# A change to a kernel

A Trainium2 kernel in raw Bass. Each change is traced through the code before it is run; then its result is given, and at the end why.

## The inputs

From the reference program:

~~~python
D_MODEL = 1024
BATCH = 1
SEQ = 1024
DEPTH = 1
D_MIX = D_MODEL
ATT_HEADS = 8
HEAD_DIM = 64
D_ATT = ATT_HEADS * HEAD_DIM
D_CONV = D_MIX - D_ATT
DILATED_PATTERNS = ((128, 1), (512, 4), (2048, 16))
ROPE_THETA = 500000.0
ROT_DIM = HEAD_DIM // 4
CONV_WIDTH = 31
N_MEM = 256
XATT_HEADS = 4
XATT_HEAD_DIM = D_MODEL // XATT_HEADS
D_FF = 4 * D_MODEL
D_IN = 3 * D_ATT + 2 * D_CONV
EPS = 1e-6
NEG_INF = -1e30
GRID_W = 64
N_ATT_HEADS = 8
ATT_HEAD_DIM = 64
D_ATT_2 = N_ATT_HEADS * ATT_HEAD_DIM
WIN_H_MAX = 8
WIN_W = 16
Q_BLOCK_W = 16
KV_BLOCK_W = Q_BLOCK_W + WIN_W
N_COL_BLOCKS = GRID_W // Q_BLOCK_W
D_REC = D_MODEL
N_REC_BLOCKS = 16
REC_BLOCK = D_REC // N_REC_BLOCKS
CONV_W = 4
LRU_C = 8.0
N_DIR = 2
D_FF_2 = 4 * D_MODEL
D_IN_2 = 3 * D_ATT_2 + 2 * D_REC + 2 * D_MODEL
SPLITS = [int(v) for v in np.cumsum([D_ATT_2, D_ATT_2, D_ATT_2, D_REC, D_REC, D_MODEL])]
_drawn_inputs = setup_inputs
def setup_inputs(seed=0):
    out = dict(first_inputs(seed))
    for name, value in second_inputs(seed + 1).items():
        if name != "x":
            out[name + "_2"] = value
    return out
def setup_inputs(seed=0):
    import zlib
    import numpy as np
    out = dict(_drawn_inputs(seed))
    spreads = {}
    factors = {'norm_mix_g': 4.801,
     'conv_ln_g': 3.589,
     'conv_ln_b': 3.203,
     'norm_x_g': 8.0,
     'norm_mem_g': 8.0,
     'norm_mlp_g': 7.876,
     'rpb_2': 56.895,
     'b_rg_a_2': 28.092,
     'b_rg_i_2': 8.0}
    for name, (base, spread) in spreads.items():
        noise = np.random.default_rng([zlib.crc32(name.encode()), seed]).standard_normal(out[name].shape)
        drawn = base * np.exp(spread * noise) if base else spread * noise
        out[name] = __import__('jax').numpy.asarray(drawn.astype(out[name].dtype))
    for name, factor in factors.items():
        out[name] = (out[name] * factor).astype(out[name].dtype)
    return out
~~~

## The kernel

This version passes the check below. Parts that the changes do not touch are left out, as marked.

~~~python
from contextlib import ExitStack, contextmanager
import numpy as np
import concourse.bass as bass
from concourse import mybir
F32 = mybir.dt.float32
F32R = mybir.dt.float32r
ALU = mybir.AluOpType
ACT = mybir.ActivationFunctionType
AX = mybir.AxisListType
P = 128
SEQ = 1024
D = 1024
KB = D // P
TT = SEQ // P
HALF = 512
HEADS = 8
DH = 64
D_ATT = HEADS * DH
D_CONV = D - D_ATT
CONV_BLOCKS = D_CONV // P
TAPS = 31
MID = (TAPS - 1) // 2
N_MEM = 256
# ... lines 24 to 37 left out
PARAMS = {}
# ... lines 39 to 43 left out
    PARAMS[_name] = _at
    _at += _n
N_PARAMS = _at
B_Q, B_K, B_V, B_U, B_Y, B_GA, B_GR = 0, 4, 8, 12, 20, 28, 36
# ... lines 48 to 64 left out
    before = [0]
# ... lines 66 to 70 left out
    before = {t: t.count for t in per_turn}
# ... lines 72 to 80 left out
def build(nc, io):
    with ExitStack() as ctx:
# ... lines 83 to 86 left out
        def at(name, offset, shape, dtype=F32):
            return nc.alloc_sbuf_tensor_at(name, [P] + list(shape), dtype, offset=BASE + offset)
# ... lines 89 to 95 left out
        A_hi, A_lo = at("A_hi", o_a, [KB, SEQ], F32R), at("A_lo", o_a + 32768, [KB, SEQ], F32R)
        B_hi, B_lo = at("B_hi", o_b, [KB, SEQ], F32R), at("B_lo", o_b + 32768, [KB, SEQ], F32R)
        H = at("H", o_h, [KB, SEQ])
# ... lines 99 to 101 left out
        rstd = at("rstd", o_rstd, [SEQ])
        acc = at("acc", o_acc, [SEQ])
        T = [at(f"t{i}", o_t + i * KIB4, [SEQ]) for i in range(3)]
        par = at("par", o_const, [N_PARAMS])
        o = o_const + 4 * N_PARAMS + (-4 * N_PARAMS) % 32
        ident = at("ident", o, [P])
# ... lines 108 to 114 stand in the diff
        lru_c, lru_e, lru_s = small[:, 16:32], small[:, 32:48], small[:, 48:64]
        Q, K = at("Q", o_b, [4, SEQ]), at("K", o_b + 16384, [4, SEQ])
        V, O = at("V", o_b + 32768, [TT, D_ATT]), at("O", o_b + 49152, [TT, D_ATT])
        U = at("U", o_h, [CONV_BLOCKS, SEQ])
        cosT, sinT = at("cosT", o_h + 16384, [SEQ]), at("sinT", o_h + 20480, [SEQ])
        cacc = at("cacc", o_h + 28672, [SEQ])
        MK = at("MK", o_h + 16384, [MASK_W])
        P1 = [at(f"P1_{i}", o_a + i * KIB4, [SEQ]) for i in range(2)]
        PT1 = [at(f"PT1_{i}", o_a + (2 + i) * KIB4, [TT, P]) for i in range(2)]
        QZ1 = [at(f"QZ1_{i}", o_a + 32768 + 512 * i, [P]) for i in range(2)]
        XQ = at("XQ", o_a, [KB, SEQ])
        MH, ML = at("MH", o_a + 32768, [KB, N_MEM], F32R), at("ML", o_a + 40960, [KB, N_MEM], F32R)
        XKT = at("XKT", o_a + 49152, [KB, N_MEM])
        XV = at("XV", o_a + 57344, [2, D])
        MSQ = at("MSQ", o_a + 49152, [KB, N_MEM])
        macc, mstd = at("macc", o_a + 57344, [N_MEM]), at("mstd", o_a + 58368, [N_MEM])
        MT = at("MT", o_t, [KB, N_MEM])
        XP = [at(f"XP{i}", o_t + 1024 * i, [N_MEM]) for i in range(2)]
        XPT = [at(f"XPT{i}", o_a + 32768 + 8192 * i, [2, SEQ]) for i in range(2)]
        RU, RC = T[1], at("RU", o_h, [SEQ])
        R_ = [at(f"R{i}", o_h + KIB4 * (1 + i), [SEQ]) for i in range(2)]
        I_ = [at(f"I{i}", o_h + KIB4 * (3 + i), [SEQ]) for i in range(2)]
        Z_ = [at(f"Z{i}", o_h + KIB4 * (5 + i), [SEQ]) for i in range(2)]
# ... lines 138 to 145 left out
        psum = ctx.enter_context(nc.psum_tensor("psum", [P, 8 * HALF], F32))
        PJ = [psum[:, 1024 * s:1024 * s + 1024] for s in range(2)]
        PX = psum[:, 2048:4096]
        names = ("params raw0 raw1 w_split products free0 free1 x_in0 x_in1 "
# ... lines 150 to 163 left out
        S = {n: sem(n) for n in names}
        raw_in = [S["raw0"], S["raw1"]]
        free = [S["free0"], S["free1"]]
        def pcol(name, i=0):
            start = i + PARAMS[name]
            return par[:, bass.ds(start, 1)] if not isinstance(start, int) else par[:, start:start + 1]
        def block_of(t, k):
            return t[:, k, :] if isinstance(k, int) else t[:, bass.ds(k, 1), :].rearrange("p a b -> p (a b)")
# ... lines 172 to 177 left out
        def _(sp):
            sp.dma_start(par[:], io["params"]).then_inc(S["params"], 16)
            for t, n in ((ident, "ident"), (ones_d, "ones_d"), (ones_c, "ones_c"), (rot, "rot")):
                sp.dma_start(t[:], io[n]).then_inc(S["params"], 16)
            for i in range(2):
                sp.dma_start(H[:, 4 * i:4 * i + 4, :], io["x"][:, 4 * i:4 * i + 4, :]).then_inc(S[f"x_in{i}"], 16)
# ... lines 184 to 210 left out
            for m in range(KB):
                sp.wait_ge(S["y_ready"], m + 1)
                sp.dma_start(io["y"][:, m, :], H[:, m, :]).then_inc(S["y_out"], 16)
            sp.wait_ge(S["y_out"], 16 * KB)
        @block.gpsimd
        def _(pool):
            chain = Tally(pool, S["pool_chain"])
            pool.wait_ge(S["params"], 80)
            pool.memset(eps, EPS).then_inc(S["zeroed"], 1)
            def split(q, s):
# ... lines 221 to 227 stand in the diff
                if start == 0:
                    split(0, 0)
# ... lines 230 to 237 left out
            def stage_queries(stages, qt, staged, scores):
                with loop(pool, 0, 4, {chain: 0, staged: 16}) as m:
                    for t in range(TT):
                        for h in range(2):
# ... lines 242 to 250 stand in the diff
                    pool.wait_ge(scores, 16 * m + 16)
            splits(0, ROUNDS["qkv"] + 6)
            splits_ahead = ROUNDS["w_out"]
            pool.wait_ge(S["products"], 2 * (ROUNDS["qkv"] + 6))
            zero_stages(QZ1, None)
            pool.wait_ge(S["roped"], 8)
            stage_queries(QZ1, Q, Tally(pool, S["staged"]), S["scores"])
            splits(splits_ahead, ROUNDS["qkv2"] + 6)
            pool.wait_ge(S["r_lo"], KB)
            pool.wait_ge(S["b2_done"], 12)
            zero_stages(QZ2, None)
            stage_queries(QZ2, Q, Tally(pool, S["staged2"]), S["scores2"])
            splits(ROUNDS["att_out"], N_ROUNDS)
        @block.tensor
        def _(pe):
            T_products = S["products"]
            def job(q, s, x, kblocks=KB, order=None, ready=None, width=SEQ, turned=False):
                pe.wait_ge(S["w_split"], 2 * q + s + 1)
                if not (isinstance(q, int) and q == 0):
                    pe.wait_ge(free[s], q)
                hi, lo = x
                order = order or list(range(kblocks))
                if turned:
                    for r in range(width // P):
                        for k in order:
                            for i, (a, b) in enumerate(((hi, w_hi), (lo, w_hi), (hi, w_lo))):
                                last = pe.matmul(PJ[s][:, P * r:P * r + P], a[:, k, P * r:P * r + P], b[:, s, k, :],
# ... lines 278 to 280 left out
                step = min(width, HALF)
                for k in order:
                    if ready and ready[1][k] is not None:
                        pe.wait_ge(ready[0], ready[1][k])
                    for i, (w, b) in enumerate(((w_hi, hi), (w_hi, lo), (w_lo, hi))):
# ... lines 286 to 316 left out
            pe.wait_ge(S["params"], 80)
            rounds("glu", 4, A, stats=norm_stats(0), ready=norm_ready(0))
            with pe.Fori(0, 2) as mm:
                def turn(i):
                    g = 6 * mm + i
                    pe.wait_ge(free[i % 2], 3 * mm + (ROUNDS["qkv"] + i // 2 + 1))
                    if i % 3 == 0:
                        if i == 3:
                            pe.wait_ge(S["v_copied"], 2 * mm + 1)
# ... lines 326 to 340 left out
                pe.wait_ge(S["v_copied"], 2 * mm + 2)
            def attention(kt, v, stages, probs_buf, pt_buf, first, tiles, sems):
                staged, scores, masked, probs, probs_t, copied_t, pv, attended = (S[n] for n in sems)
                pb = parts_before(tiles)
                with pe.Fori(0, 4) as m:
# ... lines 346 to 356 left out
                    def turn(st):
                        t, h = st // 2, st % 2
                        pe.wait_ge(probs, 16 * m + (st + 1))
# ... lines 360 to 363 left out
                    def values(st):
                        t, h = st // 2, st % 2
                        pe.wait_ge(copied_t, pb[16] * m + pb[st + 1])
# ... lines 367 to 413 left out
            pe.matmul(PX[:, 1024:1024 + N_MEM], ones_d[:], macc[:], start=True, stop=True).then_inc(S["m_stat"], 1)
# ... lines 415 to 422 left out
            pe.wait_ge(free[0], ROUNDS["xo"])
            pe.wait_ge(free[1], ROUNDS["xo"])
            def x_score(i):
                h, t = i // TT, i % TT
                if i >= 2:
                    pe.wait_ge(S["x_exp"], i - 1)
# ... lines 429 to 432 left out
            def x_turn(i):
                pe.wait_ge(S["x_probs"], i + 1)
                if i >= 2:
                    pe.wait_ge(S["x_copied"], i - 1)
# ... lines 437 to 440 left out
            def x_values(g):
                h, c = g // 2, HALF * (g % 2)
                pe.wait_ge(S["x_copied"], 4 * g + 4)
# ... lines 444 to 473 left out
            def rec_round(m, slot, first=False):
# ... lines 475 to 481 left out
                for d in range(2):
                    for g in range(2):
                        if d or not first:
                            pe.wait_ge(S["r_sig"], 4 * m + (2 * d + g - 1))
                        for h in range(2):
                            last = pe.matmul(PX[:, 1024 * g + HALF * h:1024 * g + HALF * h + HALF],
                                             WG[slot][:, 2 * d + g, :], RU[:, HALF * h:HALF * h + HALF],
# ... lines 489 to 497 left out
            with pe.Fori(0, 2) as mm:
                def turn_v(i):
                    pe.wait_ge(S["b2_done"], 6 * mm + (i + 1))
                    if i == 3:
                        pe.wait_ge(S["v2_copied"], 2 * mm + 1)
                    for t in range(TT):
                        last = pe.transpose(PX[:, P * t:P * t + P], T[2][:, P * t:P * t + P], ident[:])
# ... lines 505 to 509 left out
                pe.wait_ge(S["v2_copied"], 2 * mm + 2)
            pe.wait_ge(S["b2_done"], 12)
            attention(K, V, QZ2, P2, PT2, NB_FIRST, NB_TILES,
                      ("staged2", "scores2", "masked2", "probs2", "probs_t2", "copied_t2", "pv2", "attended2"))
            turn_output(S["o2_turned"], S["o2_lo"], S["o2_hi"])
# ... lines 515 to 519 left out
            rounds("w_out2", 4, A, ready=(S["split_lo"], [k + 1 for k in range(KB)]))
            mlp("ff2", B, A, 4, 1)
            norm_stats(5)()
# ... lines 523 to 531 stand in the diff
                "lam_exp g_sig split_hi v2_copied probs2 copied_t2 o2_hi b2_done").split()}
            def evacuated(q, s):
                act.wait_ge(free[s], q + 1)
# ... lines 535 to 554 stand in the diff
                norm_block(0, m, "mix_g", A_hi)
            norm_std(0)
            act.wait_ge(S["norm_acc"], 8)
            act.wait_ge(S["norm_lo"], 8)
            act.dma_start(cosT[:], io["cos"]).then_inc(S["mask_in"], 16)
# ... lines 560 to 574 stand in the diff
            def soft_step(m, st, tiles, scale, probs_buf, pt_buf, sems):
                t, h = st // 2, st % 2
                masked, probs_t, pv = (S[n] for n in sems[:3])
# ... lines 578 to 584 stand in the diff
                pb = parts_before(tiles)
# ... lines 586 to 592 stand in the diff
                        soft_step(2 * mm + sub, st, [TT] * TT, DH ** -0.5, P1, PT1,
                                  ("masked", "probs_t", "pv", "probs", "copied_t"))
                store_conv(mm + 2, mm + 3)
            for c in range(CONV_BLOCKS):
# ... lines 597 to 615 stand in the diff
            act.dma_start(MT[:].rearrange("p a b -> p (a b)"), io["mem"]).then_inc(S["mem_in"], 16)
            per = {tallies["norm_hi"]: 2, tallies["norm_sq"]: 2}
            with loop(act, 0, 4, per) as i:
                for s in range(2):
                    evacuated(i + q0, s)
                    norm_block(1, 2 * i + s, "x_g", B_hi)
# ... lines 622 to 644 stand in the diff
                act.wait_ge(S["x_turned"], i + 1)
# ... lines 646 to 657 stand in the diff
                if i:
                    x_copy(i - 1)
                if i > 4 and i % 4 == 1:
# ... lines 661 to 663 left out
            with loop(act, 0, 4, per) as i:
                for s in range(2):
                    evacuated(i + ROUNDS["xo"], s)
                    norm_block(2, 2 * i + s, "mlp_g", A_hi)
            def mlp(name, u, n, gain, hi, layer):
                q0 = ROUNDS[name]
                norm_std(n)
# ... lines 671 to 678 stand in the diff
                        up(c, i, 1)
                per = {tallies["norm_sq"]: 2}
                if n == 2:
                    per[tallies["sq2"]] = 2
                if hi is not None:
                    per[tallies["norm_hi"]] = 2
                with loop(act, 0, 4, per) as i:
                    for s in range(2):
                        evacuated(i + (q0 + 8 * (FF_CHUNKS - 1) + 4), s)
                        norm_block(n + 1, 2 * i + s, gain, hi)
            mlp("ff", (B_hi, B_lo), 2, "ln1_g", A_hi, 0)
            act.wait_ge(S["norm_acc"], 32)
# ... lines 691 to 698 stand in the diff
            with loop(act, 0, KB, {tallies["r_biased"]: 1, tallies["r_y"]: 1, tallies["r_sig"]: 4, tallies["r_z"]: 4,
# ... lines 700 to 728 stand in the diff
                    gate(B_GR, m + ROUNDS["rec_out"], m)
                    evacuated(m + ROUNDS["rec_out"], 0)
# ... lines 731 to 751 stand in the diff
                act.dma_start(BE[h][:].rearrange("p a b -> p (a b)"), io["rel_bias"][h]).then_inc(S["bias_in"], 16)
            with loop(act, 0, 3, {tallies["probs2"]: 16, tallies["copied_t2"]: parts_before(NB_TILES)[16]}) as m:
# ... lines 754 to 757 left out
                    act.dma_start(BE[h][:].rearrange("p a b -> p (a b)"), io["rel_bias"][2 * m + (2 + h)]).then_inc(S["bias_in"], 16)
            for st in range(16):
# ... lines 760 to 766 stand in the diff
                for s in range(2):
                    m = 2 * i + s
                    fetch(m, s)
# ... lines 770 to 776 stand in the diff
            with loop(act, 0, 4, {tallies["norm_hi"]: 2, tallies["norm_sq"]: 2}) as i:
                for s in range(2):
                    evacuated(i + ROUNDS["w_out2"], s)
                    norm_block(4, 2 * i + s, "ln2_g", B_hi)
            mlp("ff2", (A_hi, A_lo), 4, None, None, 1)
            norm_std(5)
        @block.vector
        def _(dve):
# ... lines 785 to 789 left out
            def take(q, s, out, in1, op=ALU.mult):
                wait_job(dve, q, s)
                dve.tensor_tensor(out, PJ[s], in1, op).then_inc(free[s], 1)
            def norm_block(n, m, gain, hi=None, lo=None):
                if lo is not None:
                    scale = ln1_gain[:, bass.ds(m, 1)] if gain == "ln1_g" else pcol(gain, m)
                    dve.wait_ge(S["norm_hi"], m + (8 * n + 1))
                    tl["norm_lo"](dve.scalar_tensor_tensor(block_of(lo, m), block_of(H, m), scale,
                                                           f32(block_of(hi, m)), ALU.mult, ALU.subtract))
                if n == 3:
                    dve.wait_ge(S["sq2"], m + 1)
                    chain(dve.tensor_tensor(T[1][:], T[1][:], T[0][:], ALU.add))
                dve.wait_ge(S["norm_sq"], m + (8 * n + 1))
                tl["norm_acc"](dve.tensor_tensor(acc[:], acc[:], T[2][:], ALU.add))
            def norm_std(n):
                dve.wait_ge(S["std"], n + 1)
                chain(dve.reciprocal(rstd[:], rstd[:]))
            def tap(tile, order):
                j = ([MID] + [j for j in range(TAPS) if j != MID])[order]
                w = par[:, bass.ds(tile + (PARAMS["conv_w"] + CONV_BLOCKS * j), 1)]
                u = lambda a, b: U[:, bass.ds(tile, 1), a:b].rearrange("p a b -> p (a b)")
                sh = j - MID
                if order == 0:
                    chain(dve.tensor_scalar(cacc[:], u(0, SEQ), w, pcol("conv_b", tile), ALU.mult, ALU.add))
                    return
                a, b = max(0, -sh), min(SEQ, SEQ - sh)
                done = tl["conv_done"] if order == TAPS - 1 else chain
# ... lines 817 to 823 stand in the diff
            e_, r_, s_, q_ = (T[0][:, 16 * i:16 * i + 16] for i in range(4))
            chain(dve.tensor_scalar(r_, e_, 2.0, None, ALU.add))
            chain(dve.reciprocal(r_, r_))
            chain(dve.tensor_tensor(s_, e_, r_, ALU.mult))
            chain(dve.tensor_tensor(r_, s_, s_, ALU.mult))
            chain(dve.memset(q_, 1.0 / 19.0))
            for odd in (17, 15, 13, 11, 9, 7, 5, 3, 1):
                chain(dve.tensor_tensor(q_, q_, r_, ALU.mult))
                chain(dve.tensor_scalar(q_, q_, 1.0 / odd, None, ALU.add))
            chain(dve.tensor_tensor(q_, q_, s_, ALU.mult))
            lam = par[:, PARAMS["lam"]:PARAMS["lam"] + 16]
            chain(dve.tensor_scalar(r_, lam, -1.0, 0.0, ALU.mult, ALU.max))
            chain(dve.scalar_tensor_tensor(q_, q_, 2.0, r_, ALU.mult, ALU.add))
            chain(dve.tensor_scalar(lru_c, q_, 8.0, None, ALU.mult))
            chain(dve.tensor_scalar(lru_e, q_, -8.0, None, ALU.mult))
            tl["lam_ready"](dve.tensor_scalar(lru_s, q_, -16.0, None, ALU.mult))
            for m in range(KB):
                if m % 4 == 0:
                    dve.wait_ge(S[f"x_in{m // 4}"], 16)
                norm_block(0, m, "mix_g", A_hi, A_lo)
            norm_std(0)
            with loop(dve, 0, 4, {chain: 1}) as i:
                q = i + ROUNDS["glu"]
                take(q, 1, T[0][:], rstd[:])
                dve.wait_ge(S["gate"], i + 1)
                take(q, 0, T[0][:], rstd[:])
                dve.wait_ge(free[0], q + 1)
                chain(dve.tensor_tensor(block_of(U, i), T[0][:], T[1][:], ALU.mult))
            dve.wait_ge(S["mask_in"], 32)
            with loop(dve, 0, 2, {chain: 30 + 8, tl["roped"]: 4, tl["conv_done"]: 1}) as mm:
                def finish(i):
                    dve.wait_ge(S["turned"], 6 * mm + (i + 1))
                    if i % 3:
                        t, out = T[i % 2], block_of(K if i % 3 == 2 else Q, 2 * mm + i // 3)
                        chain(dve.tensor_tensor(T[2][:], PX[:, 1024:2048], sinT[:], ALU.mult))
                        chain(dve.tensor_tensor(t[:], t[:], cosT[:], ALU.mult))
                        tl["roped"](dve.tensor_tensor(out, t[:], T[2][:], ALU.add))
                at_tap = 0
                for i in range(6):
                    take(3 * mm + (ROUNDS["qkv"] + i // 2), i % 2, T[i % 2][:], rstd[:])
# ... lines 864 to 869 left out
                dve.wait_ge(S["conv_stored"], mm + 1)
            def soft_steps(m, first_tiles, tiles, scale, probs_buf, mask, sems, between=None):
# ... lines 872 to 874 left out
                def out(st):
# ... lines 876 to 878 left out
                    attended(dve.tensor_scalar(O[:, t, bass.ds(2 * DH * m + DH * h, DH)],
                                               PX[:, 1024 + HALF * h:1024 + HALF * h + DH], rinv[:, h:h + 1], None, ALU.mult))
                for st in range(16):
                    t, h = st // 2, st % 2
                    w = P * tiles[t]
# ... lines 884 to 890 stand in the diff
                    if between:
                        between(st)
# ... lines 893 to 896 left out
            with loop(dve, 0, 2, {chain: 64 + 30, tl["masked"]: 32, tl["attended"]: 32, tl["conv_done"]: 1}) as mm:
                for sub in range(2):
# ... lines 899 to 901 left out
                    soft_steps(2 * mm + sub, [0] * TT, [TT] * TT, DH ** -0.5, P1,
                               lambda t, h: MK[:, SEQ - P - P * t:2 * SEQ - P - P * t],
                               ("scores", "probs_t", "pv", "masked", "attended"), between)
                dve.wait_ge(S["conv_stored"], mm + 3)
            chain(dve.tensor_tensor(T[0][:], U[:, 0, :], U[:, 1, :], ALU.add))
            chain(dve.tensor_tensor(T[0][:], T[0][:], U[:, 2, :], ALU.add))
            tl["ln_sum"](dve.tensor_tensor(T[0][:], T[0][:], U[:, 3, :], ALU.add))
            dve.wait_ge(S["ln_mean"], 1)
            for c in range(CONV_BLOCKS):
                tl["ln_centred"](dve.tensor_tensor(U[:, c, :], U[:, c, :], PX[:, 0:SEQ], ALU.subtract))
            dve.wait_ge(S["ln_sq"], 2)
            tl["ln_added"](dve.tensor_tensor(T[0][:], T[1][:], T[2][:], ALU.add))
            for c in (2, 3):
                dve.wait_ge(S["ln_sq"], c + 1)
                tl["ln_added"](dve.tensor_tensor(T[0][:], T[0][:], T[1 + c % 2][:], ALU.add))
            for m in range(4):
                dve.wait_ge(S["o_hi"], m + 1)
                tl["o_lo"](dve.tensor_tensor(A_lo[:, m, :], PJ[m % 2], f32(A_hi[:, m, :]), ALU.subtract))
            dve.wait_ge(S["ln_std"], 1)
            chain(dve.reciprocal(acc[:], acc[:]))
            for c in range(CONV_BLOCKS):
                tl["ln_scaled"](dve.tensor_tensor(U[:, c, :], U[:, c, :], acc[:], ALU.mult))
            for c in range(CONV_BLOCKS):
                dve.wait_ge(S["ln_hi"], c + 1)
# ... lines 926 to 947 left out
            dve.wait_ge(S["m_sq"], 1)
            tl["m_acc"](dve.tensor_reduce(macc[:], MSQ[:].rearrange("p k t -> p t k"), AX.X, ALU.add))
            xq_round(1)
            dve.wait_ge(S["m_std"], 1)
# ... lines 952 to 955 left out
            dve.wait_ge(S["m_hi"], 1)
# ... lines 957 to 959 left out
            def x_norm(i):
                h = i % 2
                dve.wait_ge(S["x_exp"], i + 1)
                chain(dve.reciprocal(rinv[:, h:h + 1], rsum[:, h:h + 1]))
                tl["x_probs"](dve.tensor_scalar(XP[h][:], XP[h][:], rinv[:, h:h + 1], None, ALU.mult))
            def x_out(g):
                for f in range(2):
                    dve.wait_ge(S["x_hi"], 2 * g + f + 1)
# ... lines 968 to 980 left out
            def mlp(name, u, n, gain, hi, lo, layer):
                q0 = ROUNDS[name]
                norm_std(n)
                def up(c):
                    with loop(dve, 0, 4, {tl["u_lo"]: 2}) as i:
                        for s in range(2):
                            m = 2 * i + s
                            wait_job(dve, 8 * c + i + q0, s)
                            dve.scalar_tensor_tensor(T[s][:], PJ[s], 0.0, rstd[:], ALU.max, ALU.mult).then_inc(free[s], 1)
                            dve.wait_ge(S["u_sq"], 8 * c + m + (32 * layer + 1))
# ... lines 991 to 1005 left out
            with loop(dve, 0, KB, rec_per) as m:
                q = m + ROUNDS["rec_in"]
                take(q, 0, T[0][:], rstd[:])
                dve.wait_ge(S["r_biased"], m + 1)
# ... lines 1010 to 1018 left out
                dve.wait_ge(S["r_sig"], 4 * m + 4)
                for d in range(2):
                    chain(dve.tensor_tensor(I_[d][:], I_[d][:], RU[:], ALU.mult))
                for d in range(2):
                    dve.wait_ge(S["r_z"], 4 * m + (2 * d + 1))
                    tl["r_sq"](dve.scalar_tensor_tensor(Z_[d][:], T[2][:], 1.0, Z_[d][:], ALU.add, ALU.mult))
                for d in range(2):
                    dve.wait_ge(S["r_root"], 2 * m + (d + 1))
# ... lines 1027 to 1030 left out
                dve.wait_ge(S["r_y"], m + 1)
                tl["r_out"](dve.tensor_tensor(Z_[0][:], Z_[0][:], acc[:], ALU.mult))
                dve.wait_ge(S["r_hi"], m + 1)
                tl["r_lo"](dve.tensor_tensor(block_of(B_lo, m), Z_[0][:], f32(block_of(B_hi, m)), ALU.subtract))
            def gated_rec(i, first):
                for s in range(2):
                    q = 2 * i + (ROUNDS["rec_out"] + s)
                    take(q, 1, T[0][:], rstd[:])
                    dve.wait_ge(S["g_sig"], 2 * i + (s + 1))
# ... lines 1040 to 1045 left out
            dve.wait_ge(S["b2_free"], 1)
            with dve.Fori(0, 2) as mm:
                for i in range(6):
                    if i >= 2:
                        dve.wait_ge(S["b2_done"], 6 * mm + (i - 1))
                    take(3 * mm + (ROUNDS["qkv2"] + i // 2), i % 2, T[i % 2][:], rstd[:])
                dve.wait_ge(S["b2_done"], 6 * mm + 6)
# ... lines 1053 to 1066 left out
            for m in range(4):
                dve.wait_ge(S["o2_hi"], m + 1)
                tl["o2_lo"](dve.tensor_tensor(B_lo[:, m, :], PJ[m % 2], f32(B_hi[:, m, :]), ALU.subtract))
            with loop(dve, 0, 4, {tl["att_sum"]: 2}) as i:
                for s in range(2):
                    q = 2 * i + (ROUNDS["att_out"] + s)
                    take(q, 1, T[0][:], rstd[:])
                    dve.wait_ge(S["g_sig"], 2 * i + (KB + s + 1))
                    take(q, 0, T[0][:], T[0][:])
                    dve.wait_ge(free[0], q + 1)
                    dve.wait_ge(S[f"mixed_in{s}"], 16 * i + 16)
                    tl["att_sum"](dve.tensor_tensor(block_of(H, 2 * i + s), T[0][:], T[1 + s][:], ALU.add))
            for k in range(KB):
                dve.wait_ge(S["split_hi"], k + 1)
# ... lines 1081 to 1085 left out
                chain(dve.scalar_tensor_tensor(H[:, m, :], H[:, m, :], pcol("final_g", m), T[1][:], ALU.mult, ALU.mult))
# ... lines 1087 to 1092 left out
def dilated_mask():
# ... lines 1094 to 1097 left out
    scale = DH ** 0.5
# ... lines 1099 to 1112 left out
def window_masks():
# ... lines 1114 to 1119 left out
    rows = np.where((d >= -4) & (d <= 3), 0.0, -1e30).astype(np.float32)
# ... lines 1121 to 1126 left out
def lay_out(i):
# ... lines 1128 to 1143 left out
    params = np.concatenate([c.reshape(-1, P) for c in cols]).T
# ... lines 1145 to 1178 left out
~~~

## The check

Each version is built for the chip and then run in the instruction-level simulator with its race detector on. The run must end, and the outputs must be finite and agree with the reference within bounds. A version can fail by a data race, a semaphore race, a deadlock, NaN or inf, wrong values, a read of memory that it has not written, or a refusal by the build. The simulator fills memory that was never written with NaN and refuses most reads of bytes that still belong to an earlier tile.

## Change 1, to the kernel above

~~~diff
--- before.py
+++ after.py
@@ -108,7 +108,7 @@
         ones_d = at("ones_d", o + 512, [P])
         ones_c = at("ones_c", o + 1024, [P])
         rot = at("rot", o + 1536, [P])
-        small = at("small", o + 2048, [72])
+        small = at("small", o + 2048, [76])
         mx, nmx, rsum, rinv = (small[:, 2 * i:2 * i + 2] for i in range(4))
         eps = small[:, 8:9]
         ln1_gain = small[:, 64:72]
@@ -221,7 +221,7 @@
                 pool.wait_ge(raw_in[s], 16 * q + 16)
                 if not (isinstance(q, int) and q == 0):
                     pool.wait_ge(S["products"], 2 * q + s - 1)
-                pool.wait_ge(S["params"], 80)
+                pool.tensor_tensor(small[:, 12:13], eps, eps, ALU.mult)
                 chain(pool.tensor_scalar(w_hi[:, s], raw[:, s], 1.0, 1.0, ALU.mult, ALU.mult))
                 pool.tensor_tensor(w_lo[:, s], raw[:, s], f32(w_hi[:, s]), ALU.subtract).then_inc(S["w_split"], 1)
             def splits(start, end):
@@ -242,9 +242,7 @@
                             st = 2 * t + h
                             if st >= 2:
                                 pool.wait_ge(scores, 16 * m + (st - 1))
-                            else:
-                                pool.wait_ge(S["params"], 80)
-                            pool.wait_ge(S["params"], 80)
+                            pool.tensor_tensor(small[:, 12:13], eps, eps, ALU.mult)
                             rows = slice(DH * h, DH * h + DH)
                             src = qt[rows, bass.ds(m, 1), P * t:P * t + P].rearrange("p a b -> p (a b)")
                             staged(pool.tensor_copy(stages[h][rows, :], src))
@@ -523,9 +521,8 @@
         @block.scalar
         def _(act):
             chain = Tally(act, S["act_chain"])
-            def activate(*args, **kw):
-                act.wait_ge(S["params"], 80)
-                return act.activation(*args, **kw)
+            def take_waits():
+                act.activation(small[:, 10:11], small[:, 8:9], ACT.Copy)
             tallies = {n: Tally(act, S[n]) for n in (
                 "norm_hi norm_sq std sq2 std1 gate v_copied conv_stored probs copied_t ln_sq ln_std ln_act ln_hi o_hi "
                 "m_sq m_std m_hi x_exp x_copied x_hi u_hi u_sq r_biased r_sig r_z r_root r_y r_hi "
@@ -535,20 +532,22 @@
             def norm_block(n, m, gain, hi=None):
                 if hi is not None:
                     scale = ln1_gain[:, bass.ds(m, 1)] if gain == "ln1_g" else pcol(gain, m)
-                    tallies["norm_hi"](activate(block_of(hi, m), block_of(H, m), ACT.Copy, scale=scale))
+                    tallies["norm_hi"](act.activation(block_of(hi, m), block_of(H, m), ACT.Copy, scale=scale))
                 if not (isinstance(m, int) and n == 0 and m == 0):
                     act.wait_ge(S["norm_acc"], m + 8 * n)
+                take_waits()
                 if n == 3:
-                    tallies["sq2"](activate(T[0][:], block_of(H, m), ACT.Square, scale=pcol("final_g", m)))
-                tallies["norm_sq"](activate(T[2][:], block_of(H, m), ACT.Square))
+                    tallies["sq2"](act.activation(T[0][:], block_of(H, m), ACT.Square, scale=pcol("final_g", m)))
+                    take_waits()
+                tallies["norm_sq"](act.activation(T[2][:], block_of(H, m), ACT.Square))
             def norm_std(n):
                 act.wait_ge(S["stats"], n + 1)
-                tallies["std"](activate(rstd[:], PX[:, 0:SEQ], ACT.Sqrt, bias=eps))
+                tallies["std"](act.activation(rstd[:], PX[:, 0:SEQ], ACT.Sqrt, bias=eps))
             act.wait_ge(S["params"], 80)
             act.wait_ge(S["zeroed"], 1)
             lam = par[:, PARAMS["lam"]:PARAMS["lam"] + 16]
-            tallies["lam_exp"](activate(T[0][:, 0:16], lam, ACT.Abs))
-            tallies["lam_exp"](activate(T[0][:, 0:16], T[0][:, 0:16], ACT.Exp, scale=-1.0))
+            tallies["lam_exp"](act.activation(T[0][:, 0:16], lam, ACT.Abs))
+            tallies["lam_exp"](act.activation(T[0][:, 0:16], T[0][:, 0:16], ACT.Exp, scale=-1.0))
             for m in range(KB):
                 if m % 4 == 0:
                     act.wait_ge(S[f"x_in{m // 4}"], 16)
@@ -560,15 +559,15 @@
             act.dma_start(sinT[:], io["sin"]).then_inc(S["mask_in"], 16)
             with loop(act, 0, 4, {tallies["gate"]: 1}) as i:
                 evacuated(i + ROUNDS["glu"], 1)
-                tallies["gate"](activate(T[1][:], T[0][:], ACT.Sigmoid))
+                tallies["gate"](act.activation(T[1][:], T[0][:], ACT.Sigmoid))
             def store_conv(tile, n):
                 act.wait_ge(S["conv_done"], n)
-                tallies["conv_stored"](activate(block_of(U, tile), cacc[:], ACT.Copy))
+                tallies["conv_stored"](act.activation(block_of(U, tile), cacc[:], ACT.Copy))
             with loop(act, 0, 2, {tallies["v_copied"]: 2, tallies["conv_stored"]: 1}) as mm:
                 for i in range(2):
                     act.wait_ge(S["turned"], 6 * mm + (3 * i + 1))
                     dst = V[:, :, bass.ds(2 * P * mm + P * i, P)]
-                    tallies["v_copied"](activate(dst, PX[:, 0:SEQ].rearrange("p (t c) -> p t c", c=P), ACT.Copy))
+                    tallies["v_copied"](act.activation(dst, PX[:, 0:SEQ].rearrange("p (t c) -> p t c", c=P), ACT.Copy))
                 store_conv(mm, mm + 1)
             act.wait_ge(S["roped"], 8)
             act.dma_start(MK[:], io["dilated_mask"]).then_inc(S["mask_in"], 16)
@@ -578,7 +577,7 @@
                 probs, copied_t = tallies[sems[3]], tallies[sems[4]]
                 w = P * tiles[t]
                 act.wait_ge(masked, 16 * m + (st + 1))
-                probs(activate(probs_buf[h][:, 0:w], probs_buf[h][:, 0:w], ACT.Exp, bias=nmx[:, h:h + 1],
+                probs(act.activation(probs_buf[h][:, 0:w], probs_buf[h][:, 0:w], ACT.Exp, bias=nmx[:, h:h + 1],
                                      scale=scale, accum_out=rsum[:, h:h + 1]))
                 if st >= 2:
                     act.wait_ge(pv, 16 * m + (st - 1))
@@ -586,7 +585,7 @@
                 for part in range((tiles[t] + 3) // 4):
                     act.wait_ge(probs_t, pb[16] * m + (pb[st] + part + 1))
                     a, b = 4 * part, min(4 * part + 4, tiles[t])
-                    copied_t(activate(pt_buf[h][:, a:b, :].rearrange("p a b -> p (a b)"), PX[:, P * a:P * b], ACT.Copy))
+                    copied_t(act.activation(pt_buf[h][:, a:b, :].rearrange("p a b -> p (a b)"), PX[:, P * a:P * b], ACT.Copy))
             with loop(act, 0, 2, {tallies["probs"]: 32, tallies["copied_t"]: 64, tallies["conv_stored"]: 1}) as mm:
                 for sub in range(2):
                     for st in range(16):
@@ -597,19 +596,19 @@
                 act.wait_ge(S["ln_centred"], c + 1)
                 if c >= 2:
                     act.wait_ge(S["ln_added"], 1)
-                tallies["ln_sq"](activate(T[1 + c % 2][:], U[:, c, :], ACT.Square))
+                tallies["ln_sq"](act.activation(T[1 + c % 2][:], U[:, c, :], ACT.Square))
             for m in range(4):
                 act.wait_ge(S["o_turned"], m + 1)
-                tallies["o_hi"](activate(A_hi[:, m, :], PJ[m % 2], ACT.Copy))
+                tallies["o_hi"](act.activation(A_hi[:, m, :], PJ[m % 2], ACT.Copy))
             act.wait_ge(S["ln_var"], 1)
-            tallies["ln_std"](activate(acc[:], PX[:, 1024:2048], ACT.Sqrt, bias=eps))
+            tallies["ln_std"](act.activation(acc[:], PX[:, 1024:2048], ACT.Sqrt, bias=eps))
             for c in range(CONV_BLOCKS):
                 act.wait_ge(S["ln_scaled"], c + 1)
                 if c >= 2:
                     act.wait_ge(S["ln_lo"], c - 1)
                 t = T[1 + c % 2]
-                tallies["ln_act"](activate(t[:], U[:, c, :], ACT.Silu, scale=pcol("conv_ln_g", c), bias=pcol("conv_ln_b", c)))
-                tallies["ln_hi"](activate(A_hi[:, 4 + c, :], t[:], ACT.Copy))
+                tallies["ln_act"](act.activation(t[:], U[:, c, :], ACT.Silu, scale=pcol("conv_ln_g", c), bias=pcol("conv_ln_b", c)))
+                tallies["ln_hi"](act.activation(A_hi[:, 4 + c, :], t[:], ACT.Copy))
             act.dma_start(H[:], io["x"]).then_inc(S["x_back"], 16)
             q0 = ROUNDS["w_out"]
             act.wait_ge(S["ln_lo"], 4)
@@ -622,23 +621,23 @@
             norm_std(1)
             wait_job(act, ROUNDS["xq"] - 1, 1)
             act.wait_ge(S["mem_in"], 16)
-            tallies["m_sq"](activate(MSQ[:], MT[:], ACT.Square))
+            tallies["m_sq"](act.activation(MSQ[:], MT[:], ACT.Square))
             act.wait_ge(S["m_stat"], 1)
-            tallies["m_std"](activate(mstd[:], PX[:, 1024:1024 + N_MEM], ACT.Sqrt, bias=eps))
+            tallies["m_std"](act.activation(mstd[:], PX[:, 1024:1024 + N_MEM], ACT.Sqrt, bias=eps))
             act.wait_ge(S["m_norm"], 1)
-            tallies["m_hi"](activate(MH[:], MT[:], ACT.Copy))
+            tallies["m_hi"](act.activation(MH[:], MT[:], ACT.Copy))
             with act.Fori(0, 4) as i:
                 for s in range(2):
                     wait_job(act, i + ROUNDS["xk"], s)
-                    activate(block_of(XKT, 2 * i + s), PJ[s][:, 0:N_MEM], ACT.Copy).then_inc(free[s], 1)
+                    act.activation(block_of(XKT, 2 * i + s), PJ[s][:, 0:N_MEM], ACT.Copy).then_inc(free[s], 1)
             with act.Fori(0, 4) as i:
                 for s in range(2):
                     wait_job(act, i + ROUNDS["xv"], s)
-                    activate(XV[:, :, bass.ds(2 * P * i + P * s, P)],
+                    act.activation(XV[:, :, bass.ds(2 * P * i + P * s, P)],
                                    PJ[s][:, 0:N_MEM].rearrange("p (r c) -> p r c", c=P), ACT.Copy).then_inc(free[s], 1)
             def x_exp(i):
                 act.wait_ge(S["x_max"], i + 1)
-                tallies["x_exp"](activate(XP[i % 2][:], PJ[i % 2][:, 0:N_MEM], ACT.Exp, bias=nmx[:, i % 2:i % 2 + 1],
+                tallies["x_exp"](act.activation(XP[i % 2][:], PJ[i % 2][:, 0:N_MEM], ACT.Exp, bias=nmx[:, i % 2:i % 2 + 1],
                                                 scale=X_DH ** -0.5, accum_out=rsum[:, i % 2:i % 2 + 1]))
             def x_copy(i):
                 h, t = i // TT, i % TT
@@ -646,12 +645,12 @@
                 if t == 0 and h >= 2:
                     act.wait_ge(S["x_pv"], 4 * (h - 1))
                 src = PX[:, HALF * (i % 2):HALF * (i % 2) + N_MEM].rearrange("p (k c) -> p k c", c=P)
-                tallies["x_copied"](activate(XPT[h % 2][:, :, P * t:P * t + P], src, ACT.Copy))
+                tallies["x_copied"](act.activation(XPT[h % 2][:, :, P * t:P * t + P], src, ACT.Copy))
             def x_out(g):
                 for f in range(2):
                     act.wait_ge(S["x_pv"], 2 * g + f + 1)
                     c = HALF * (g % 2)
-                    tallies["x_hi"](activate(B_hi[:, 2 * (g // 2) + f, c:c + HALF],
+                    tallies["x_hi"](act.activation(B_hi[:, 2 * (g // 2) + f, c:c + HALF],
                                                    PX[:, 1024 + HALF * f:1024 + HALF * f + HALF], ACT.Copy))
             for i in range(X_HEADS * TT):
                 x_exp(i)
@@ -671,8 +670,8 @@
                 def up(c, i, s):
                     evacuated(8 * c + i + q0, s)
                     m = 2 * i + s
-                    tallies["u_hi"](activate(block_of(u[0], m), T[s][:], ACT.Square))
-                    tallies["u_sq"](activate(T[s][:], T[s][:], ACT.Square))
+                    tallies["u_hi"](act.activation(block_of(u[0], m), T[s][:], ACT.Square))
+                    tallies["u_sq"](act.activation(T[s][:], T[s][:], ACT.Square))
                 with loop(act, 0, FF_CHUNKS, {tallies["u_hi"]: 8, tallies["u_sq"]: 8}) as c:
                     with loop(act, 0, 4, {tallies["u_hi"]: 2, tallies["u_sq"]: 2}) as i:
                         up(c, i, 0)
@@ -691,8 +690,8 @@
             act.wait_ge(S["norm_lo"], 32)
             act.dma_start(io["x_spill"], H[:]).then_inc(S["spilled"], 16)
             act.wait_ge(S["mean2"], 1)
-            tallies["std"](activate(rstd[:], T[0][:], ACT.Sqrt))
-            tallies["std1"](activate(T[1][:], PX[:, 0:SEQ], ACT.Sqrt, bias=eps))
+            tallies["std"](act.activation(rstd[:], T[0][:], ACT.Sqrt))
+            tallies["std1"](act.activation(T[1][:], PX[:, 0:SEQ], ACT.Sqrt, bias=eps))
             act.dma_start(io["std_spill"], T[1][:]).then_inc(S["std_out"], 16)
             act.wait_ge(S["lam_ready"], 1)
             act.wait_ge(S["spilled"], 16)
@@ -700,29 +699,29 @@
                                    tallies["r_root"]: 2, tallies["r_hi"]: 1, chain: 2}) as m:
                 q = m + ROUNDS["rec_in"]
                 evacuated(q, 0)
-                tallies["r_biased"](activate(RC[:], T[0][:], ACT.Identity, bias=pcol("b_in", m + B_U)))
+                tallies["r_biased"](act.activation(RC[:], T[0][:], ACT.Identity, bias=pcol("b_in", m + B_U)))
                 evacuated(q, 1)
-                tallies["r_y"](activate(acc[:], T[0][:], ACT.Gelu_apprx_tanh, bias=pcol("b_in", m + B_Y)))
+                tallies["r_y"](act.activation(acc[:], T[0][:], ACT.Gelu_apprx_tanh, bias=pcol("b_in", m + B_Y)))
                 for d in range(2):
                     act.wait_ge(S["r_gates"], 4 * m + (2 * d + 1))
-                    tallies["r_sig"](activate(R_[d][:], PX[:, 0:SEQ], ACT.Sigmoid, bias=pcol("b_rg_a", m + 8 * d)))
+                    tallies["r_sig"](act.activation(R_[d][:], PX[:, 0:SEQ], ACT.Sigmoid, bias=pcol("b_rg_a", m + 8 * d)))
                     act.wait_ge(S["r_gates"], 4 * m + (2 * d + 2))
-                    tallies["r_sig"](activate(I_[d][:], PX[:, 1024:2048], ACT.Sigmoid, bias=pcol("b_rg_i", m + 8 * d)))
+                    tallies["r_sig"](act.activation(I_[d][:], PX[:, 1024:2048], ACT.Sigmoid, bias=pcol("b_rg_i", m + 8 * d)))
                 for d in range(2):
-                    chain(activate(Z_[d][:], R_[d][:], ACT.Tanh, scale=lru_c[:, bass.ds(m + 8 * d, 1)]))
+                    chain(act.activation(Z_[d][:], R_[d][:], ACT.Tanh, scale=lru_c[:, bass.ds(m + 8 * d, 1)]))
                 for d in range(2):
                     if d:
                         act.wait_ge(S["r_sq"], 2 * m + 1)
-                    tallies["r_z"](activate(T[2][:], R_[d][:], ACT.Exp, scale=lru_s[:, bass.ds(m + 8 * d, 1)]))
-                    tallies["r_z"](activate(R_[d][:], R_[d][:], ACT.Exp, scale=lru_e[:, bass.ds(m + 8 * d, 1)]))
+                    tallies["r_z"](act.activation(T[2][:], R_[d][:], ACT.Exp, scale=lru_s[:, bass.ds(m + 8 * d, 1)]))
+                    tallies["r_z"](act.activation(R_[d][:], R_[d][:], ACT.Exp, scale=lru_e[:, bass.ds(m + 8 * d, 1)]))
                 for d in range(2):
                     act.wait_ge(S["r_sq"], 2 * m + (d + 1))
-                    tallies["r_root"](activate(Z_[d][:], Z_[d][:], ACT.Sqrt))
+                    tallies["r_root"](act.activation(Z_[d][:], Z_[d][:], ACT.Sqrt))
                 act.wait_ge(S["r_out"], m + 1)
-                tallies["r_hi"](activate(block_of(B_hi, m), Z_[0][:], ACT.Copy))
+                tallies["r_hi"](act.activation(block_of(B_hi, m), Z_[0][:], ACT.Copy))
             def gate(bias_block, q, m):
                 evacuated(q, 1)
-                tallies["g_sig"](activate(T[0][:], T[0][:], ACT.Sigmoid, bias=pcol("b_in", m + bias_block)))
+                tallies["g_sig"](act.activation(T[0][:], T[0][:], ACT.Sigmoid, bias=pcol("b_in", m + bias_block)))
             with loop(act, 0, 4, {tallies["g_sig"]: 2}) as i:
                 for s in range(2):
                     m = 2 * i + s
@@ -731,21 +730,21 @@
                     act.dma_start(block_of(io["mixed_spill"], m), T[1 + s][:]).then_inc(S[f"mixed_out{s}"], 16)
             for s in range(2):
                 act.wait_ge(S[f"mixed_out{s}"], 16 * 4)
-            activate(small[:, 10:11], small[:, 8:9], ACT.Copy).then_inc(S["b2_free"], 1)
+            act.activation(small[:, 9:10], small[:, 8:9], ACT.Copy).then_inc(S["b2_free"], 1)
             with loop(act, 0, 2, {tallies["b2_done"]: 6, tallies["v2_copied"]: 2}) as mm:
                 for i in range(6):
                     evacuated(3 * mm + (ROUNDS["qkv2"] + i // 2), i % 2)
                     kind, m = i % 3, 2 * mm + i // 3
                     if kind == 0:
-                        tallies["b2_done"](activate(T[2][:], T[i % 2][:], ACT.Identity, bias=pcol("b_in", m + B_V)))
+                        tallies["b2_done"](act.activation(T[2][:], T[i % 2][:], ACT.Identity, bias=pcol("b_in", m + B_V)))
                     elif kind == 1:
-                        tallies["b2_done"](activate(block_of(Q, m), T[i % 2][:], ACT.Identity,
-                                                          bias=small[:, bass.ds(m + 12, 1)], scale=DH ** -0.5))
+                        tallies["b2_done"](act.activation(block_of(Q, m), T[i % 2][:], ACT.Identity,
+                                                          bias=small[:, bass.ds(m + 72, 1)], scale=DH ** -0.5))
                     else:
-                        tallies["b2_done"](activate(block_of(K, m), T[i % 2][:], ACT.Identity, bias=pcol("b_in", m + B_K)))
+                        tallies["b2_done"](act.activation(block_of(K, m), T[i % 2][:], ACT.Identity, bias=pcol("b_in", m + B_K)))
                         act.wait_ge(S["v2_turned"], 2 * mm + (i // 3 + 1))
                         dst = V[:, :, bass.ds(2 * P * mm + P * (i // 3), P)]
-                        tallies["v2_copied"](activate(dst, PX[:, 0:SEQ].rearrange("p (t c) -> p t c", c=P), ACT.Copy))
+                        tallies["v2_copied"](act.activation(dst, PX[:, 0:SEQ].rearrange("p (t c) -> p t c", c=P), ACT.Copy))
             act.dma_start(CM[:], io["col_mask"]).then_inc(S["masks2"], 16)
             act.dma_start(RM[:].rearrange("p a b -> p (a b)"), io["row_mask"]).then_inc(S["masks2"], 16)
             for h in range(2):
@@ -760,7 +759,7 @@
                 soft_step(3, st, NB_TILES, 1.0, P2, PT2, ("masked2", "probs_t2", "pv2", "probs2", "copied_t2"))
             for m in range(4):
                 act.wait_ge(S["o2_turned"], m + 1)
-                tallies["o2_hi"](activate(B_hi[:, m, :], PJ[m % 2], ACT.Copy))
+                tallies["o2_hi"](act.activation(B_hi[:, m, :], PJ[m % 2], ACT.Copy))
             def fetch(m, s):
                 act.dma_start(T[1 + s][:], block_of(io["mixed_spill"], m)).then_inc(S[f"mixed_in{s}"], 16)
             with loop(act, 0, 4, {tallies["g_sig"]: 2}) as i:
@@ -770,7 +769,7 @@
                     gate(B_GA, m + ROUNDS["att_out"], m)
                     act.wait_ge(S["att_sum"], m + 1)
             for k in range(KB):
-                tallies["split_hi"](activate(A_hi[:, k, :], H[:, k, :], ACT.Copy))
+                tallies["split_hi"](act.activation(A_hi[:, k, :], H[:, k, :], ACT.Copy))
             act.wait_ge(S["split_lo"], KB)
             act.dma_start(H[:], io["x_spill"]).then_inc(S["x_back2"], 16)
             act.dma_start(T[1][:], io["std_spill"]).then_inc(S["std_in"], 16)
@@ -817,7 +816,7 @@
                 done(dve.scalar_tensor_tensor(cacc[:, a:b], u(a + sh, b + sh), w, cacc[:, a:b], ALU.mult, ALU.add))
             chain(dve.memset(acc[:], 0.0))
             dve.wait_ge(S["params"], 80)
-            chain(dve.tensor_scalar(small[:, 12:16], par[:, PARAMS["b_in"]:PARAMS["b_in"] + 4], DH ** -0.5, None, ALU.mult))
+            chain(dve.tensor_scalar(small[:, 72:76], par[:, PARAMS["b_in"]:PARAMS["b_in"] + 4], DH ** -0.5, None, ALU.mult))
             final_g, ln1_g = (par[:, PARAMS[n]:PARAMS[n] + KB] for n in ("final_g", "ln1_g"))
             chain(dve.tensor_tensor(ln1_gain, final_g, ln1_g, ALU.mult))
             dve.wait_ge(S["lam_exp"], 2)
@@ -884,7 +883,7 @@
                     dve.wait_ge(scores, 16 * m + (st + 1))
                     if st >= 2:
                         dve.wait_ge(probs_t, pb[16] * m + pb[st - 1])
-                    dve.wait_ge(S["params"], 80)
+                    dve.memset(small[:, 11:12], 0.0)
                     chain(dve.tensor_tensor_reduce(probs_buf[h][:, 0:w], PJ[h][:, 0:w], mask(t, h), 1.0, -3e38,
                                                    ALU.add, ALU.max, accum_out=mx[:, h:h + 1]))
                     masked(dve.tensor_scalar(nmx[:, h:h + 1], mx[:, h:h + 1], -scale, None, ALU.mult))
~~~

### Trace

1. Hunks in order.
- `small` grows from 72 to 76 columns, 288 to 304 bytes per partition.
- Pool `split`: the wait on `params` gives way to a write of `small[:, 12:13]` that reads `eps`, which is `small[:, 8:9]`.
- Pool `stage_queries`: the `params` waits go, and the same small multiply is added.
- ACT: the `activate` wrapper becomes `take_waits`, which reads column 8 and writes column 10. `norm_block` calls it once, and twice for n == 3.
- All other `activate` calls become `act.activation` with the same operands.
- The `b2_free` activation writes column 9 instead of 10.
- The query bias moves from columns 12:16 to 72:76, both at its DVE write and at its ACT read.
- DVE `soft_steps`: a `params` wait becomes a memset of column 11.

2. Column map of `small`. `mx, nmx, rsum, rinv` take 0:8, `eps` takes 8, and `lru_c, lru_e, lru_s` take 16:32, 32:48 and 48:64. `ln1_gain` takes 64:72 and the query bias now takes 72:76. Scratch columns are 9 (ACT, once), 10 (ACT), 11 (DVE) and 12 (Pool). No scratch column has two engines. Had the bias stayed in 12:16, Pool's scratch would have destroyed its first column; `small[:, 72:76]` in the write and `bass.ds(m + 72, 1)` in the read move together. With `m = 2 * mm + i // 3`, the values are 0, 1, 2, 3, so the read covers columns 72 to 75, inside 76.

3. Space after `small`. It begins at `o + 2048` and ends 16 bytes later than before. The region sizes (lines 89 to 95) and the buffers of lines 138 to 145 are left out, so no total can be formed. Nothing printed starts at `o + 2336`. The growth is 16 bytes.

4. Do the removed waits guard anything? `params` is raised only by five DMAs of 16 each, so 80 is its final value. Pool runs `pool.wait_ge(S["params"], 80)` before the memset of `eps`. ACT runs the same wait before its first activation, since `norm_block`, `norm_std` and the rest are called below it. DVE waits for 80 before writing the query bias, long before `soft_steps`. Every removed wait was already met on its own queue and never cleared in the printed lines. The other waits (`norm_acc`, `masked`, `scores`, `probs_t`) remain in place.

5. First Pool trip. The order is `pool.memset(eps, EPS).then_inc(S["zeroed"], 1)`, then in `split(0, 0)` the wait `raw_in[0] >= 16`, then `pool.tensor_tensor(small[:, 12:13], eps, eps, ALU.mult)`. Does the read of `eps` precede the end of the memset? Pool itself never waits on `zeroed` in the printed lines, and `raw_in` counts a DMA. This is a read after a write on one engine with no semaphore between.

6. Which rule applies on Pool? The Trainium skill's GPSIMD reference says that consecutive Pool instructions are not a barrier between different Q7 cores, but that core k serves its own sixteen partitions of every instruction and starts the next only when it has finished its share of the previous one. The memset and the multiply have the same partitions, 0 to 127, so each core reads only what it wrote itself. The stale-read hazard on that page needs partitions written by a different core, which is not the case here. The code nevertheless wraps the `w_hi` write in `chain` before the `w_lo` read, so its author was stricter there. A detector that demands a semaphore even on the same core would report column 8; this is the main residual risk.

7. Repeated writes of column 12. Each is followed in `split` by `chain(pool.tensor_scalar(...))` and in `stage_queries` by `staged(pool.tensor_copy(...))`. The body of Tally is left out, but `chain` feeds dependent reads directly, as in the polynomial on DVE, so it must hold the engine until its instruction ends. On one Q7 core the writes fall in order. No instruction reads column 12. The value is EPS squared, finite, and used nowhere.

8. Pool operand legality: SBUF in and out, fp32, shape [128, 1] on all three, a plain elementwise multiply. No PSUM is touched. Both inputs start at the same partition.

9. `take_waits` on ACT. The first call is in `norm_block(0, 0, "mix_g", A_hi)`, after `act.wait_ge(S["zeroed"], 1)`. Column 8 is therefore written and ordered before the read. Later reads of column 8 by `bias=eps` and by Pool are only reads, and nothing writes `eps` again in the printed lines.

10. Column 10 on ACT is written again by each call. For m = 0 the next instruction is `tallies["norm_sq"](...)`, whose tally is awaited; for m = 1 the `norm_hi` tally and the `norm_acc` wait also lie between. In the n = 3 form, `sq2` lies between the two calls. ScalarE is strict FIFO per the skill's tensor engine page, and column 10 is never read. The `b2_free` activation uses column 9, so it also meets no earlier write.

11. Does `take_waits` disturb a counter? It carries no `then_inc`. The loop's strides such as `{norm_hi: 2, norm_sq: 2}` count only tallied instructions, so first trip, middle and last keep their values. The same is true of Pool's multiply: `w_split` still rises once per split, and `staged` still rises 16 per m.

12. DVE memset of column 11. It sits after the waits on `scores` and `probs_t` and before `chain(dve.tensor_tensor_reduce(...))`. It has no reader and no increment; the chained reduction separates two memsets. `chain: 64 + 30` for two subs of 16 steps counts two chained instructions per step and does not include this one.

13. Query bias. DVE writes 72:76 under `chain` early, ahead of `lam_ready`. ACT executes `act.wait_ge(S["lam_ready"], 1)` before the recurrent loop and reads 72 onwards only after `b2_free`. The write is therefore complete and ordered. `tensor_scalar` over four columns keeps its shape, and no other printed write reaches 72:76.

14. Names. The diff removes `activate`, and every printed call is rewritten, including `store_conv`, `gate`, `x_out` and `soft_step`. ACT lines left out (661 to 663, 754 to 757) are not visible; line 754 onward surrounds DMA work. A remaining `activate` there cannot be established.

15. Weighing. The removed waits are all redundant, the columns are disjoint, and no counter moves. The riskiest new access is Pool's first read of `eps` directly after its own memset; it closes on each core working through its own partitions in order, though no semaphore stands there. The forecast is a pass, with a data race on `small[:, 8:9]` as the chief alternative.

Verdict before the run: it passes the check (chance of passing: 62 in 100).

### Result

The version failed with a data race.

~~~text
RaceCondition: Single-core race (core 0)
READ(small_67) without proper synchronization with prior op WRITE(small_67) which is Pool instruction #5, but this READ is only synchronized with Pool instructions through #4.
Prior Instruction I-281 :  PL Memset wait:S[params]>=80 out=[dt.float32@small_67_set+8:[[76, 128], [1, 1]]] mode=Const constant=897988541  update:S[zeroed]++1
Current Instruction I-283 :  PL TensorTensor wait:S[raw0]>=16 out=[dt.float32@small_67_set+12:[[76, 128], [1, 1]]] in=[dt.float32@small_67_set+8:[[76, 128], [1, 1]], dt.float32@small_67_set+8:[[76, 128], [1, 1]]] op=AluOpType.mult 
~~~

## Trying a fix

Step 5 found this: Pool instruction #5 (I-281) writes `small` at +8 and raises `zeroed`, while I-283 reads +8 waiting only on `raw0`, which leaves Pool synchronized through #4. Pool must wait for `zeroed` once, before every `split` and `stage_queries` multiply.

~~~diff
--- before.py
+++ after.py
@@ -218,4 +218,5 @@
             pool.wait_ge(S["params"], 80)
             pool.memset(eps, EPS).then_inc(S["zeroed"], 1)
+            pool.wait_ge(S["zeroed"], 1)
             def split(q, s):
                 pool.wait_ge(raw_in[s], 16 * q + 16)
~~~

The wait counts the memset's own increment, so every later Pool read of `eps` follows the finished write. It changes no count and cannot deadlock, as the memset waits only for `params`. ACT's wait on `zeroed` is unaffected. Repeated writes of column 12 likely stay separated by `chain` and `staged`, whose bodies are left out. What remains is a hidden overlap behind the 16 added bytes, or another scratch-column race; both look less likely than a pass. Chance of passing: 85 in 100.

The patched version failed with a data race.

~~~text
RaceCondition: Serialization hazard (Pool instruction with Q7 core 4 reading SBUF partitions 64-79 then Pool instruction with Q7 core 0 reading SBUF partitions 64-79): the earlier instruction is Pool instruction #71 and engine Pool is only synchronized with Pool instructions through #70 when the current instruction issues; two Q7 cores both reading, or both writing, the same 16 SBUF partitions at the same time can corrupt data and hang the Pool engine (seen on trn2 hardware). Make the Pool engine wait for the earlier instruction's completion before it issues the current one.
Earlier instruction:
I-348 :  PL TensorTensor wait:S[staged]>=R[Pool_tmp_345] out=[dt.float32@small_67_set+12:[[76, 128], [1, 1]]] in=[dt.float32@small_67_set+8:[[76, 128], [1, 1]], dt.float32@small_67_set+8:[[76, 128], [1, 1]]] op=AluOpType.mult 
Current instruction:
[cut]
~~~

### A second try, on top of the first

The read of `eps` is no longer reported; the first cause was right, and its race hid a second one. Pool #71, I-348, is the added multiply in `stage_queries`. Its wait on `staged` covers only through #70. It runs on partitions 0 to 127, so core 4 reads 64-79. The current instruction is cut; the code's next one, for `h = 1`, is the `tensor_copy` on `rows` 64 to 127, where cores are counted from partition 64, so core 0 reads 64-79. The change set this off by adding a full-height instruction with no wait before the copy. The two need either a completion wait, an explicit drain of Pool between them, or one start partition. Giving the multiply the copy's `rows` keeps every count; `chain` would need the loop's `chain: 0` changed. `split` works on 128 partitions throughout.

~~~diff
--- before.py
+++ after.py
@@ -244,6 +244,6 @@
                             if st >= 2:
                                 pool.wait_ge(scores, 16 * m + (st - 1))
-                            pool.tensor_tensor(small[:, 12:13], eps, eps, ALU.mult)
                             rows = slice(DH * h, DH * h + DH)
+                            pool.tensor_tensor(small[rows, 12:13], small[rows, 8:9], small[rows, 8:9], ALU.mult)
                             src = qt[rows, bass.ds(m, 1), P * t:P * t + P].rearrange("p a b -> p (a b)")
                             staged(pool.tensor_copy(stages[h][rows, :], src))
~~~

Multiply and copy now start at partition 0 for `h = 0` and at 64 for `h = 1`, so each core keeps the same sixteen partitions in both. The wait on `staged` after each copy orders the turn from one half to the other and back to a full-height `split`. No count or size moves. Left-out `zero_stages` lines, a later scratch race on ACT or DVE, or an overlap behind `small` remain the risks, none of them pointed to by the printed code. Chance of passing: 83 in 100.

The patched version passed the check.

The run confirms that both reported faults are gone and that the 16 added bytes brought no refusal; the patched version was not run on a chip. The `rows` edit cures the core hazard without another wait. That holds because a wait on `staged` follows each copy; Tally's body is left out, but the message shows such a wait on I-348. The wait on `zeroed` stands once, after the memset and ahead of every Pool read of `eps`, and holds Pool until its own memset ends. What is given up is the full height of the multiply in `stage_queries`, now 64 partitions a turn.

## Why change 1 failed

Two rules decide the case, each from a message. The first: a Pool read of bytes that an earlier Pool instruction wrote must follow a wait that covers that write, or an explicit drain of Pool after it. Pool did not read `eps` in the printed lines of the passing kernel; ACT read it after `act.wait_ge(S["zeroed"], 1)`.

The second: two Pool instructions in which different Q7 cores read, or write, the same 16 partitions need a wait or an explicit drain between them. Before the change no other Pool compute instruction in the printed turn stood between one `staged` copy and the next, so the wait on `staged` separated every change of start partition. The message calls this hazard seen on trn2 hardware, so here a chip is at risk and not the check alone.

On a chip (not run) both operands start at partition 0 and span 128, so each core reads what it wrote; the Trainium skill describes stale reads only across different cores. A stale value would land in column 12, which no printed line reads, so only the checker objects.

The trace in hindsight. Step 5 found the exact pair and said "Pool itself never waits on `zeroed` in the printed lines". Step 6 then closed it because "each core reads only what it wrote itself". That took the GPSIMD page's cross-core warning for the whole rule of the check, assuming that the race detector grants same-core order without a semaphore.

The printed code spoke against it: `chain(pool.tensor_scalar(w_hi[:, s], ...))` stands before the Pool read of `w_hi`, over the same partitions. Step 6 quoted this and called it the author being "stricter", though it is the pattern for just such a dependence. Step 15 kept the race only as an alternative.

The second fault was missed. Step 7 followed only the writes of column 12, and step 8 compared the multiply's own operands. Neither set its start partition beside `rows = slice(DH * h, DH * h + DH)` of the copy that follows.

Steps 2, 4 and 11 agree with the code and with the patched version.

To carry over. When an added Pool instruction reads bytes that an earlier Pool instruction wrote, look for a wait on Pool that covers that write, or an explicit drain of Pool between the two, even if both use the same partitions; an increment awaited only by another engine does not order the pair for this check, unless Pool then waits for something which that engine raises after its own wait. Then compare its start partition with those of its Pool neighbours: where they differ and both instructions read, or both write, the same 16 partitions, a wait, an explicit drain or a common start is needed.
